# A change to a kernel

A Trainium2 kernel in Tile. Each change is traced through the code before it is run; then its result is given, and at the end why.

## The inputs

From the reference program:

~~~python
D_MODEL = 2048
BATCH = 1
SEQ = 256
DEPTH = 2
HEAD_DIM = 128
HA = 8
GA = 2
RA = HA // GA
HB = 8
WIN = 128
BLK = 128
GRID_W = 64
NA_KH = 8
NA_KW = 16
ROT_DIM = HEAD_DIM // 4
ROPE_THETA = 500000.0
D_FF = 5632
CONV_W = 3
EPS = 1e-6
NEG_INF = -1e30
QA_W = HA * HEAD_DIM
KA_W = GA * HEAD_DIM
QB_W = HB * HEAD_DIM
IN_SIZES = (QA_W, KA_W, KA_W, QB_W, QB_W, QB_W, D_MODEL, D_MODEL)
IN_COLS = QA_W + 2 * KA_W + 3 * QB_W + 2 * D_MODEL
kernel_name = "hybrid_window_gqa_neighbourhood_convffn_adaln"
_drawn_inputs = setup_inputs
def setup_inputs(seed: int = 0) -> dict:
    key = jax.random.key(seed)
    ks = jax.random.split(key, 22)
    def nrm(k, shape, scale):
        return jax.random.normal(k, shape, jnp.float32) * scale
    L, D = DEPTH, D_MODEL
    return {
        "x": nrm(ks[0], (BATCH, SEQ, D), 1.0),
        "c": nrm(ks[1], (BATCH, D), 1.0),
        "ada_w": nrm(ks[2], (L, D, 6 * D), 0.5 * D ** -0.5),
        "ada_b": nrm(ks[3], (L, 6 * D), 0.02),
        "norm_mix": 1.0 + nrm(ks[4], (L, D), 0.05),
        "norm_ffn": 1.0 + nrm(ks[5], (L, D), 0.05),
        "w_in": nrm(ks[6], (L, D, IN_COLS), D ** -0.5),
        "qn_a": 1.0 + nrm(ks[7], (L, HEAD_DIM), 0.05),
        "kn_a": 1.0 + nrm(ks[8], (L, HEAD_DIM), 0.05),
        "qn_b": 1.0 + nrm(ks[9], (L, HEAD_DIM), 0.05),
        "kn_b": 1.0 + nrm(ks[10], (L, HEAD_DIM), 0.05),
        "sink_a": nrm(ks[11], (L, HA), 1.0),
        "rel_bias_b": nrm(ks[12], (L, HB, 2 * NA_KH - 1, 2 * NA_KW - 1), 0.5),
        "w_proj_a": nrm(ks[13], (L, QA_W, D), QA_W ** -0.5),
        "w_proj_b": nrm(ks[14], (L, QB_W, D), QB_W ** -0.5),
        "w_out": nrm(ks[15], (L, D, D), D ** -0.5),
        "w_up": nrm(ks[16], (L, D, 2 * D_FF), D ** -0.5),
        "conv_w": nrm(ks[17], (L, CONV_W, 2 * D_FF), CONV_W ** -0.5),
        "conv_b": nrm(ks[18], (L, 2 * D_FF), 0.02),
        "w_down": nrm(ks[19], (L, D_FF, D), D_FF ** -0.5),
    }
def setup_inputs(seed=0):
    import zlib
    import numpy as np
    out = dict(_drawn_inputs(seed))
    spreads = {}
    factors = {'norm_mix': 8.0,
     'qn_a': 8.0,
     'kn_a': 8.0,
     'qn_b': 8.0,
     'kn_b': 8.0,
     'sink_a': 8.0,
     'conv_b': 7.016}
    for name, (base, spread) in spreads.items():
        noise = np.random.default_rng([zlib.crc32(name.encode()), seed]).standard_normal(out[name].shape)
        drawn = base * np.exp(spread * noise) if base else spread * noise
        out[name] = __import__('jax').numpy.asarray(drawn.astype(out[name].dtype))
    for name, factor in factors.items():
        out[name] = (out[name] * factor).astype(out[name].dtype)
    return out
~~~

## The kernel

This version passes the check below. Parts that the changes do not touch are left out, as marked.

~~~python
from collections import deque
from contextlib import ExitStack, nullcontext
import concourse.bass as bass
import concourse.tile as tile
from concourse import mybir
from concourse._compat import with_exitstack
from concourse.masks import make_identity
F32 = mybir.dt.float32
F32R = mybir.dt.float32r
AF = mybir.ActivationFunctionType
ALU = mybir.AluOpType
AX = mybir.AxisListType
P = 128
L = 2
D = 2048
S = 256
KC = D // P
HEAD = 128
HA, GA, HB = 8, 2, 8
ROT = HEAD // 4
HALF = ROT // 2
FF = 5632
FC = FF // P
EPS = 1e-6
# ... lines 25 to 38 stand in the diff
        parts.append(([range(a, e) for a, e in zip(at, ends)], range(gat, gend)))
        at, gat = ends, gend
    return parts
FIRST_TURN = 3
OUT_TURNS = [range(0, FIRST_TURN)] + [[mo] for mo in range(FIRST_TURN, KC)]
ADA_PLAN_0 = [(38, 32), (58, 48), (76, 66), (84, 70), (98, 80), (108, 80), (231, 143)]
ADA_PLAN_1 = [(8, 143), (76, 166), (84, 168), (99, 176), (108, 176), (128, 184), (142, 192)]
FIRST_RATE = [1.1, 0.85, 0.7]
ENDING = 15
WARM_IN = [8, 12, 6]
OWN = {2: "o", 3: "o", 4: "b1"}
AHEAD = 2
LATE = 3
BARE = [8, 12]
# ... lines 53 to 58 stand in the diff
ADA_ORDER = [i for part in ADA_ORDER for i in part]
def block_stream(l):
    seq = []
    bare = BARE[0] if l else 0
    if l:
        for kc in range(KC):
            seq += [("w_in", kc, GATE_A // P + mo) for mo in range(SIDE)]
        for mo in range(SIDE, bare):
            seq += [("w_in", kc, GATE_A // P + mo) for kc in range(KC)]
    for parts, gates in k_parts(l):
        for g, part in zip(QKV_GROUPS, parts):
            for kc in part:
                seq += [("w_in", kc, g // P + j) for j in range(4)]
        for mo in range(bare, KC):
            seq += [("w_in", kc, GATE_A // P + mo) for kc in gates]
    for mo in range(KC):
        seq += [("w_proj_a", kc, mo) for kc in range(HA)]
    for mo in range(KC):
        seq += [("w_in", kc, GATE_B // P + mo) for kc in range(KC)]
    for mo in range(KC):
        seq += [("w_proj_b", kc, mo) for kc in range(HB)]
    for mos in OUT_TURNS:
        seq += [("w_out", kc, mo) for kc in range(KC) for mo in mos]
    for gi, chunks in enumerate(FF_GROUPS):
        cols = [c + h * FC for c in chunks for h in range(2)]
        if gi == 0:
            for kc in range(KC):
                seq += [("w_up", kc, m) for m in cols[:SIDE]]
            cols = cols[SIDE:]
        for m in cols:
            seq += [("w_up", kc, m) for kc in range(KC)]
        for mos in OUT_TURNS:
            seq += [("w_down", kc, mo) for kc in chunks for mo in mos]
    return seq
OFF, ROW = 48, 64
STREAMS = [block_stream(l) for l in range(L)]
UB = 16
NU = len(STREAMS[0]) // UB
NA = len(ADA_ORDER)
@with_exitstack
def encoder(ctx: ExitStack, tc: tile.TileContext, a: dict, out: bass.AP):
    nc = tc.nc
    pool = lambda name, bufs, **kw: ctx.enter_context(tc.tile_pool(name=name, bufs=bufs, **kw))
    skips = []
    def skip(n, p=None):
        skips.append((p or pool(f"skip{len(skips)}", 1)).tile([P, n // 4], F32, name=f"skip{len(skips)}"))
        nc.vector.memset(skips[-1][:], 0.0)
    const = pool("const", 1)
    lay = pool("lay", 2)
    rawp = pool("raw", 4)
# ... lines 109 to 115 stand in the diff
    ident = const.tile([P, P], F32, name="ident")
    make_identity(nc, ident[:])
    mean = const.tile([P, 1], F32, name="mean")
    nc.vector.memset(mean[:], 1.0 / D)
    mhalf = const.tile([P, 8], F32, name="mhalf")
    nc.vector.memset(mhalf[:], -0.5)
    eps = const.tile([P, 1], F32, name="eps")
    nc.vector.memset(eps[:], EPS)
    def load(src, shape, name, p=const, **kw):
        t = p.tile(shape, F32, name=name, **kw)
        nc.sync.dma_start(t[:], src)
        return t
    cact = const.tile([P, D], F32, name="cact")
    nc.sync.dma_start(cact[:1], a["c"])
    one = sm.tile([1, P], F32, name="one", tag="one", bufs=1)
    nc.vector.memset(one[:], 1.0)
    for i in range(0, D, 512):
        cb = ax.tile([P, 512], F32, name="cb", tag="ax")
        nc.tensor.matmul(cb[:], one[:], cact[:1, i : i + 512], start=True, stop=True)
        nc.scalar.activation(out=cact[:, i : i + 512], in_=cb[:], func=AF.Silu)
    x = const.tile([P, KC, S], F32, name="x")
    skip(64, const)
    skip(224)
    sp = pool("s", 1)
    def place(tag, n, dt, name):
        return sp.tile([P, n, S], dt, name=name, tag=tag)
    def chunks_of(p, tag, room, name, n=None):
        n = n or room
        t = p.tile([P, room * 2 * S], F32R, name=name, tag=tag)
        at = [2 * S * k + (ROW - OFF if k == n - 1 < room - 1 else 0) for k in range(n)]
        return [t[:, i : i + 2 * S].rearrange("p (a s) -> p a s", a=2) for i in at]
    def led(name):
        t = hp.tile([P, KC * 2 * S + OFF], F32R, name=name, tag="h")
        at = [0] + [OFF + 2 * S * k for k in range(1, KC)]
        return [t[:, i : i + 2 * S].rearrange("p (a s) -> p a s", a=2) for i in at]
    def paired(dt, name):
        t = ev.tile([P, 2 * S + ROW], dt, name=name, tag="u", bufs=2)
        return t[:, ROW - OFF : ROW - OFF + 2 * S].rearrange("p (a s) -> p a s", a=2)
    mods, amods, nrms, done = {}, {}, {}, {0: 0, 1: 0}
    own = {}
    def ada(l):
        mod = lay.tile([P, 96], F32, name=f"mod{l}", tag="mod")
        ab = load(a["ab"][l], [P, 96], f"ab{l}", lay, tag="ab")
        nrm = load(a["nrm"][l], [P, 2, KC], f"nrm{l}", lay, tag="nrm")
        amod = lay.tile([P, 2, KC], F32, name=f"amod{l}", tag="amod")
        mods[l], amods[l] = mod, amod
        for n, i in enumerate(ADA_ORDER):
            if l == 0 and n in OWN:
# ... lines 164 to 167 left out
                raw = t[:, KC // 2 * k : KC // 2 * (k + 1)].rearrange("p k s -> p (k s)")
            else:
                raw = rawp.tile([P, D], F32, name=f"aw{l}_{n}", tag="raw")
# ... lines 171 to 175 left out
            part, kc = divmod(i, KC)
# ... lines 177 to 184 left out
    class Paced:
# ... lines 186 to 189 left out
        def add(self, gen, rate, late=0.0):
# ... lines 191 to 214 left out
    def unit(l, u):
        raw = rawp.tile([P, UB * P], F32, name=f"w{l}_{u}", tag="raw")
# ... lines 217 to 219 left out
        at = OFF if streamed else 0
# ... lines 221 to 229 left out
    def feature_block(ps, hl, j, act, first, last):
        hi, lo = hl[:, 0, j * P : (j + 1) * P], hl[:, 1, j * P : (j + 1) * P]
        out = ps[:, : act[0].shape[-1]]
        nc.tensor.matmul(out, hi, act[0], start=first, stop=False)
        nc.tensor.matmul(ps[:, :S], hi, act[1], start=False, stop=False)
        nc.tensor.matmul(out, lo, act[0], start=False, stop=last)
    class Stream:
        def __init__(self, l):
            self.l, self.u, self.at = l, 0, UB
            self.halves = None
            self.ahead = deque()
        def prefetch(self, n):
            for _ in range(n):
# ... lines 243 to 246 left out
        def next_block(self):
            if self.at == UB:
# ... lines 249 to 252 left out
                self.u, self.at = self.u + 1, 0
            j = self.at
            self.at += 1
            return self.halves[j // 8], j % 8
        def features(self, acts, evacs, late=None, at={}):
            pss = [mm.tile([P, 512], F32, name=f"ps{self.l}_{self.u}_{self.at}_{m}", tag="mm") for m in range(len(evacs))]
            for i, act in enumerate(acts):
                if late and i == len(acts) - LATE:
                    late()
                if i in at:
                    at[i]()
                for ps in pss:
                    hl, j = self.next_block()
                    feature_block(ps, hl, j, (act[:, 0], act[:, 1]) if not isinstance(act, tuple) else act, i == 0, i == len(acts) - 1)
                    if self.at == UB:
# ... lines 268 to 270 left out
        def tokens(self, h, kcs):
            pss = [mm.tile([P, 512], F32, name=f"ps{self.l}_{self.u}_t{t}", tag="mm") for t in range(2)]
            for kc in kcs:
                for _ in range(4):
                    hl, j = self.next_block()
                j -= 3
                hi, lo = hl[:, 0, j * P : (j + 4) * P], hl[:, 1, j * P : (j + 4) * P]
                for t, ps in enumerate(pss):
                    xh, xl = (h[kc][:, i, t * P : (t + 1) * P] for i in range(2))
                    nc.tensor.matmul(ps[:], xh, hi, start=kc == kcs[0], stop=False)
                    nc.tensor.matmul(ps[:], xh, lo, start=False, stop=False)
                    nc.tensor.matmul(ps[:], xl, hi, start=False, stop=kc == kcs[-1])
# ... lines 283 to 291 stand in the diff
            for _ in range(n):
                tc.keep_in_program_order(nc.tensor.matmul(ps[:, :P], ident[:], ident[:], start=True, stop=True))
    class Squares:
        def __init__(self, name):
# ... lines 296 to 302 stand in the diff
            if mo == KC - 1:
                self.last = sq
        def total(self, i, src):
            for t in range(2):
                tc.keep_in_program_order(
                    nc.tensor.matmul(self.ps[:, i, t : t + 1], src[:, t * P : (t + 1) * P], mean[:], start=True, stop=True)
                )
        def first(self):
            self.total(0, self.acc)
            self.head = sm.tile([P, 2], F32, name="nsa", tag="nsa")
            nc.vector.tensor_scalar(out=self.head[:], in0=self.ps[:, 0], scalar1=EPS, scalar2=None, op0=ALU.add)
    def rsqrt(dst, src, n, k):
        nc.vector.tensor_scalar(out=src, in0=src, scalar1=1.0 / n, scalar2=EPS, op0=ALU.mult, op1=ALU.add)
        nc.gpsimd.tensor_tensor(out=dst, in0=src, in1=mhalf[:, :k], op=ALU.pow)
    def spread(rs, warmth=0):
        rb = ax.tile([P, 512], F32, name="rb", tag="ax")
        for t in range(2):
            tc.keep_in_program_order(
                nc.tensor.transpose(rb[:, t * P : (t + 1) * P], rs[:, t : t + 1].broadcast_to([P, P]), ident[:])
            )
        warm(warmth)
        rbs = ev.tile([P, S], F32, name="rbs", tag="sqa", bufs=1)
        nc.scalar.copy(rbs[:], rb[:, :S])
        return rbs
    def roots(ss):
# ... lines 328 to 349 stand in the diff
            if w:
                n, homes = 4, ["a", "b0", "b1", "y0", "y1", "y2"]
            else:
                n, homes = 5, ["a", "b0", "b1"]
            self.half = 320 if w else 288
            self.chunks = []
            for tag in homes + ["qn"]:
                size, k = {"a": (12, n), "b": (12, n), "y": (4, 1), "q": (4, 1)}[tag[0]]
                home, kw = (at, {"bufs": 1}) if tag == "qn" else (sp, {})
                t = home.tile([P, size * S], F32R, name=f"bare{l}_{w}_{tag}", tag=tag, **kw)
                for i in range(k):
                    off = 2 * self.half * i + (0 if self.chunks else ROW - OFF)
                    c = t[:, off : off + 2 * self.half].rearrange("p (a s) -> p a s", a=2)
                    self.chunks.append((c[:, 0, : S + 2], c[:, 1, :S]))
            assert len(self.chunks) == KC
        def add(self, kc):
            need(self.l, 48 * self.w + 2 * kc + 2)
# ... lines 367 to 376 stand in the diff
            self.sums.total(1, self.sums.last)
            ss = sm.tile([P, 2], F32, name="nss", tag="nss")
            nc.vector.tensor_tensor(out=ss[:], in0=self.sums.head[:], in1=self.sums.ps[:, 1], op=ALU.add)
            self.rs = roots(ss)
        def roots(self):
            self.rbs = spread(self.rs)
            self.h = led(f"h{self.l}_{self.w}")
            self.steps = normed(self.l, self.w, self.h, self.rbs)
# ... lines 385 to 395 stand in the diff
        n = heads * HEAD
        ss = sm.tile([P, 8], F32, name="qss", tag="qss")
        for t, ps in enumerate(pss):
            sq = at.tile([P, 512], F32, name="qsq", tag="qsq", bufs=1)
            nc.scalar.activation(out=sq[:, :n], in_=ps[:, cols : cols + n], func=AF.Square)
            nc.vector.tensor_reduce(
                out=ss[:, t * heads : (t + 1) * heads], in_=sq[:, :n].rearrange("p (h d) -> p h d", d=HEAD), axis=AX.X, op=ALU.add
            )
        rs = sm.tile([P, 8], F32, name="qrs", tag="qrs")
        rsqrt(rs[:, : 2 * heads], ss[:, : 2 * heads], HEAD, 2 * heads)
        def norm():
            qn = at.tile([P, 2, 4, HEAD], F32, name="qn", tag="qn", bufs=1)
            for t, ps in enumerate(pss):
                nc.vector.tensor_tensor(
                    out=qn[:, t, :heads],
                    in0=ps[:, cols : cols + n].rearrange("p (h d) -> p h d", d=HEAD),
                    in1=rs[:, t * heads : (t + 1) * heads].unsqueeze(2).broadcast_to([P, heads, HEAD]),
                    op=ALU.mult,
                )
            if rot is not None:
                x1, x2 = qn[:, :, :heads, :HALF], qn[:, :, :heads, HALF:ROT]
                tab = [rot[:, i].unsqueeze(2).broadcast_to([P, 2, heads, HALF]) for i in range(4)]
                tm = []
                for i in range(2):
                    z = ev.tile([P, S], F32, name=f"rt{i}", tag="z")
                    z = z[:].rearrange("p (i t h d) -> p i t h d", i=2, t=2, h=4)
                    tm += [z[:, 0, :, :heads], z[:, 1, :, :heads]]
                for i, src in enumerate((x1, x2, x2, x1)):
                    nc.vector.tensor_tensor(out=tm[i], in0=src, in1=tab[i], op=ALU.mult)
                nc.vector.tensor_tensor(out=x1, in0=tm[0], in1=tm[1], op=ALU.subtract)
                nc.vector.tensor_tensor(out=x2, in0=tm[2], in1=tm[3], op=ALU.add)
            bg.defer(lambda: turn(qn))
        def turn(qn):
            for t in range(2):
                ps = ax.tile([P, 4, P], F32, name="qtp", tag="ax")
                for h in range(heads):
                    nc.tensor.transpose(ps[:, h], qn[:, t, h], ident[:])
                nc.scalar.activation(
                    out=dst[:, :, t * P : (t + 1) * P], in_=ps[:, :heads], func=AF.Identity, scale=gain
# ... lines 435 to 437 left out
    def attend(qT, kT, v, mask, scale, sink, o):
        sc = ax.tile([P, 2, S], F32, name="sc", tag="ax")
        for t in range(2):
            nc.tensor.matmul(sc[:, t], qT[:, t * P : (t + 1) * P], kT, start=True, stop=True)
        p = at.tile([P, 2, S], F32, name="p", tag="p")
        m = sm.tile([P, 2], F32, name="m", tag="m")
        for t in range(2):
            nc.vector.tensor_tensor_reduce(
                out=p[:, t], in0=sc[:, t], in1=mask[:, t], scale=scale, scalar=-3.0e38 if sink is None else sink,
                op0=ALU.add, op1=ALU.max, accum_out=m[:, t : t + 1],
            )
        nm = sm.tile([P, 2], F32, name="nm", tag="nm")
        nc.vector.tensor_scalar(out=nm[:], in0=m[:], scalar1=-1.0, scalar2=None, op0=ALU.mult)
        den = sm.tile([P, 2], F32, name="den", tag="den")
        for t in range(2):
            nc.scalar.activation(out=p[:, t], in_=p[:, t], func=AF.Exp, bias=nm[:, t : t + 1], accum_out=den[:, t : t + 1])
        if sink is not None:
            es = sm.tile([P, 2], F32, name="es", tag="es")
            nc.scalar.activation(out=es[:], in_=nm[:], func=AF.Exp, bias=sink)
            nc.vector.tensor_tensor(out=den[:], in0=den[:], in1=es[:], op=ALU.add)
        ri = sm.tile([P, 2], F32, name="ri", tag="ri")
        nc.vector.reciprocal(out=ri[:], in_=den[:])
# ... lines 460 to 465 stand in the diff
                nc.tensor.transpose(tp[:, k, t * P : (t + 1) * P], p[:, t, k * P : (k + 1) * P], ident[:])
        pT = at.tile([P, 2, S], F32, name="pT", tag="pT", bufs=1)
        nc.scalar.copy(pT[:], tp[:])
        yield
# ... lines 470 to 475 stand in the diff
    def urgent(yes):
        return tc.high_priority() if yes else nullcontext()
    def drain(gen):
        for _ in gen:
            pass
    gens = {0: ada(0), 1: ada(1)}
    def ada_all():
        yield from gens[0]
        yield from gens[1]
    adas = ada_all()
    def plan(l, u):
        corners = (ADA_PLAN_0, ADA_PLAN_1)[l]
        for (u0, n0), (u1, n1) in zip(corners, corners[1:]):
            if u0 <= u <= u1:
                while sum(done.values()) < n0 + (n1 - n0) * (u - u0) // (u1 - u0):
                    next(adas)
# ... lines 492 to 504 stand in the diff
    mean_sq = sm.tile([P, 2], F32, name="ms_in", tag="nsa")
    with tc.high_priority():
        acc = place("y0", 4, F32, "sq_in")
        for i in range(0, KC, 4):
            sq = acc if i == 0 else place(f"y{1 + i // 4 % 2}", 4, F32, f"sq_in{i}")
            if i // 4 % 2:
                nc.vector.tensor_tensor(out=sq[:], in0=x[:, i : i + 4], in1=x[:, i : i + 4], op=ALU.mult)
            else:
                nc.scalar.activation(out=sq[:], in_=x[:, i : i + 4], func=AF.Square)
            if i:
                nc.vector.tensor_tensor(out=acc[:], in0=acc[:], in1=sq[:], op=ALU.add)
        for n in (2, 1):
            nc.vector.tensor_tensor(out=acc[:, :n], in0=acc[:, :n], in1=acc[:, n : 2 * n], op=ALU.add)
        warm(WARM_IN[0])
        ps = ax.tile([P, 2], F32, name="ss_in", tag="ss", bufs=1)
        for t in range(2):
            tc.keep_in_program_order(
                nc.tensor.matmul(ps[:, t : t + 1], acc[:, 0, t * P : (t + 1) * P], mean[:], start=True, stop=True)
            )
# ... lines 524 to 532 stand in the diff
        sink = load(a["sink"][l], [P, HA], f"sink{l}", lay, tag="sink")
        cw = load(a["cw"][l], [P, 2 * FC, 4], f"cw{l}", lay, tag="cw", bufs=1)
        nc.vector.tensor_scalar(out=gains[:, 2:3], in0=gains[:, 2:3], scalar1=SCALE, scalar2=None, op0=ALU.mult)
        rots = []
        for w in range(2):
            rot = lay.tile([P, 4, 2, HALF], F32, name=f"rot{l}_{w}", tag=f"rot{w}")
            for i, (f, g) in enumerate(((0, 0), (1, 1), (0, 1), (1, 0))):
                nc.vector.tensor_tensor(
                    out=rot[:, i], in0=cs[:, f],
                    in1=rg[:, w, g * HALF : (g + 1) * HALF].unsqueeze(1).broadcast_to([P, 2, HALF]), op=ALU.mult,
                )
            rots.append(rot)
        return gains, sink, cw, rots
    for l in range(L):
        st = Stream(l) if l == 0 else nxt
        mod = mods.get(l)
# ... lines 549 to 558 stand in the diff
        ya = place("o", 16, F32, f"ya{l}")
# ... lines 560 to 567 stand in the diff
                st.features(bare.chunks, [bare_gate(mo)])
            bg.finish(bare.steps)
            h = bare.h
        packs = [place("a", 12, F32, f"packA{l}"), place("b0", 12, F32, f"packB{l}_0"), place("b1", 12, F32, f"packB{l}_1")]
        kTa, qTa = packs[0][:, 0:3:2], packs[0][:, 4:12]
        def va(k, g):
            return packs[0][:, 2 * k + 1, g * HEAD : (g + 1) * HEAD]
        ready, heads = [0], [0]
        oA, oB = [], []
        def head_a(i):
            g = i // (HA // GA)
            if i >= 6:
                oA.append(paired(F32R, f"oA{l}_{i}"))
            elif i % 2 == 0:
                o = place(("y0", "y1", "y2")[i // 2], 4, F32R, f"oA{l}_{i}")
                oA.extend((o[:, :2], o[:, 2:]))
            yield
            yield from attend(
                qTa[:, i], kTa[:, g], lambda k: va(k, g), tables[0], SCALE, sink[:, i : i + 1], lambda: oA[i],
            )
# ... lines 588 to 599 stand in the diff
                o = place("a", 12, F32R, f"oB{l}_{hb}")
                oB.extend(o[:, 2 * i : 2 * i + 2] for i in range(6))
            elif hb == 6:
                oB.extend(chunks_of(sp, "b0", 6, f"oB{l}_{hb}", 2))
            return oB[hb]
        def attention():
            todo = [(3, head_a, i) for i in range(HA)] + [(6 + 3 * (i // 4), head_b, i) for i in range(HB)]
            live = []
            while todo or live:
                for head in list(live):
                    if next(head, bg) is bg:
                        live.remove(head)
                        heads[0] += 1
                if todo and ready[0] >= todo[0][0]:
                    live.append(todo[0][1](todo[0][2]))
                    next(live[-1])
                    todo.pop(0)
                yield
        job = attention()
        def attended(n):
            while heads[0] < n:
                next(job)
# ... lines 622 to 628 stand in the diff
            if l == 0:
                bg.pace(job0, FIRST_RATE[pi])
            for g, part in enumerate(groups):
                have_h(part)
                pss = st.tokens(h, part)
                if pi == max(0, len(parts) - 2) and g == 0:
                    gains, sink, cw, rots = small(l)
                dst = packs[g // 3][:, 4 * (g % 3) : 4 * (g % 3) + 4]
                rows = dst.rearrange("p (t a) s -> p t (a s)", t=2)
                if not last or pi > 0:
                    for t, ps in enumerate(pss):
                        if pi == 0:
                            nc.scalar.copy(rows[:, t], ps[:])
                        else:
                            nc.vector.tensor_tensor(out=rows[:, t], in0=ps[:], in1=rows[:, t], op=ALU.add)
                    pss = [rows[:, t] for t in range(2)]
# ... lines 645 to 648 left out
                vcol = {0: GA * HEAD, 4: 0, 7: 0}.get(g)
                if vcol is not None and pi == 0:
                    for t in range(2):
                        nc.scalar.copy(rows[:, t, vcol:], pss[t][:, vcol:])
                if g == 0:
                    qk_rows(pss, GA, rots[1], gains[:, 1:2], kTa, have)
                elif g < 3:
                    qk_rows(pss, 4, rots[0], gains[:, 0:1], dst, have)
                elif vcol is None:
                    qk_rows(pss, 4, None, gains[:, 3:4] if g in (3, 6) else gains[:, 2:3], dst, have)
                else:
                    have()
                if g == 2:
                    bg.add(job, ATT[l])
            have_h(gates)
            for mo in range(BARE[0] if l else 0, KC):
                def gate_a(ps):
                    src = ps
                    if pi > 0:
# ... lines 668 to 681 stand in the diff
        for tag in ("y0", "y1", "y2"):
            t = place(tag, 4, F32, f"gb{l}_{tag}")
            gb += [t[:, i] for i in range(4)]
        for i in range(2):
            t = paired(F32, f"gb{l}_{i}")
# ... lines 687 to 693 stand in the diff
        bg.finish(job)
        merged = led(f"merged{l}")
# ... lines 696 to 704 stand in the diff
            nc.vector.scalar_tensor_tensor(out=x[:, mo], in0=ps, scalar=gt, in1=x[:, mo], op0=ALU.mult, op1=ALU.add)
        sums = Squares(f"ssm{l}")
        bare = Bare(l, 1, sums)
        need(l, 48)
        ms = merged
        def out_evac(mo):
            def evac(ps):
                residual(ps, mo, 2)
                sums.add(mo)
                bare.add(mo)
            return evac
        for mos in OUT_TURNS:
            end = mos[0] == KC - 1
# ... lines 718 to 721 left out
        def conv(ps, ch, u):
            w = cw[:, ch]
            nc.scalar.activation(out=u, in_=ps, func=AF.Identity, scale=w[:, 1:2], bias=w[:, 3:4])
            for j, to, of in ((0, slice(1, S), slice(0, S - 1)), (2, slice(0, S - 1), slice(1, S))):
                nc.vector.scalar_tensor_tensor(
                    out=u[:, to], in0=ps[:, of], scalar=w[:, j : j + 1], in1=u[:, to], op0=ALU.mult, op1=ALU.add
                )
        for gi, chunks in enumerate(FF_GROUPS):
            acts = []
            homes = [(tag, n) for tag, n in (("a", 12), ("b0", 12), ("b1", 12))] if gi % 2 else [("o", 16), ("y0", 4), ("y1", 4), ("y2", 4)]
            def act_of(c):
                while len(acts) <= c - chunks[0]:
                    tag, n = homes.pop(0)
                    acts.extend(chunks_of(sp, tag, n // 2, f"act{l}_{gi}_{tag}", min(n // 2, len(chunks) - len(acts))))
                return acts[c - chunks[0]]
            sil = {}
            def level(ps):
                if ps.shape[-1] == S:
                    return ps
                z, sh = bare.level(ps)
                nc.scalar.activation(out=z[:], in_=z[:], func=AF.Identity, bias=sh[:, :1])
                return z[:]
            def g_evac(ps, c):
                u = sil[c] = paired(F32, "u")
                conv(level(ps), c, u[:, 0])
                nc.scalar.activation(out=u[:, 0], in_=u[:, 0], func=AF.Silu)
            def v_evac(ps, c):
                u = sil.pop(c)
                conv(level(ps), FC + c, u[:, 1])
                nc.vector.tensor_tensor(out=u[:, 1], in0=u[:, 1], in1=u[:, 0], op=ALU.mult)
                split(act_of(c), u[:, 1])
# ... lines 753 to 755 left out
            for cs in sets:
                fns = [lambda p, e=e, c=c: e(p, c) for c in cs for e in (g_evac, v_evac)]
                src = bare.chunks if gi == 0 and cs[0] < BARE[1] // 2 else bare.h
# ... lines 759 to 791 left out
        if l < L - 1:
            bare = over
def kernel(**inputs):
# ... lines 795 to 800 left out
    for l in range(L):
        views = {m: inp[m][l].reshape(inp[m].shape[1] // P, P, -1, P) for m in mats}
        flat = ws[l]
        for i, (m, kc, mo) in enumerate(block_stream(l)):
# ... lines 805 to 808 left out
    one = np.ones((L, ROT), np.float32)
# ... lines 810 to 819 left out
    cs = np.stack([np.cos(ang), np.sin(ang)], 0).astype(np.float32).reshape(2, 2, P, HALF).transpose(2, 0, 1, 3)
    i = np.arange(S)
    maskA = np.where(np.abs(i[:, None] - i[None, :]) <= 128, 0.0, NEG).astype(np.float32)
    maskA = maskA.reshape(2, P, S).transpose(1, 0, 2)
    rows, col = i // GRID_W, i % GRID_W
# ... lines 825 to 828 left out
    bias = inp["rel_bias_b"][:, :, dr, dc]
    bias[:, :, ~seen] = np.float32(NEG)
    bias = bias.reshape(L, HB, 2, P, S).transpose(0, 1, 3, 2, 4)
# ... lines 832 to 855 left out
~~~

## The check

Each version is built for the chip and then run in the instruction-level simulator with its race detector on. The run must end, and the outputs must be finite and agree with the reference within bounds. A version can fail by a data race, a semaphore race, a deadlock, NaN or inf, wrong values, a read of memory that it has not written, or a refusal by the build. The simulator fills memory that was never written with NaN and refuses most reads of bytes that still belong to an earlier tile. Tile gives a tile its slot at its first write; tiles of one tag take their slots in the order in which the code first writes them, while other ready work may be reordered; a deadlock over slots is found when the kernel is built.

## Change 1, to the kernel above

~~~diff
--- before.py
+++ after.py
@@ -25,14 +25,23 @@
 NEG = -1e30
 SCALE = HEAD ** -0.5
 GRID_W, NA_KH, NA_KW = 64, 8, 16
+ROWS, BAND = S // GRID_W, NA_KW // 2
+BANDS = GRID_W // BAND
+EDGE = ROWS * BAND
+NEAR = P + EDGE
 QKV_GROUPS = [1024, 0, 512, 2560, 3584, 1536, 3072, 4096, 2048]
 GATE_A, GATE_B = 4608, 6656
 FF_SIZES = [14, 17, 13]
 FF_GROUPS = [list(range(sum(FF_SIZES[:i]), sum(FF_SIZES[: i + 1]))) for i in range(3)]
-K_ENDS = [
-    [([2, 2, 2, 3, 3, 4, 4, 4, 4], 6), ([8, 8, 9, 10, 10, 11, 10, 10, 12], 13), ([KC] * 9, KC)],
-    [([KC] * 9, KC)],
-]
+K_ENDS = [[([2, 2, 2, 3, 3, 4, 4, 4, 4], 6), ([8, 8, 9, 10, 10, 11, 10, 10, 12], 13), ([KC] * 9, KC)], [([KC] * 9, KC)]]
+def natural(z, own=True):
+    if own:
+        return z.rearrange("p (r b c) -> p r b c", r=ROWS, c=BAND)
+    return z.rearrange("p (b r c) -> p r b c", r=ROWS, c=BAND)
+def banded(z, own=True):
+    if own:
+        return z.rearrange("p (b r c) -> p b r c", r=ROWS, c=BAND)
+    return z.rearrange("p (r b c) -> p b r c", r=ROWS, c=BAND)
 def k_parts(l):
     parts, at, gat = [], [0] * len(QKV_GROUPS), 0
     for ends, gend in K_ENDS[l]:
@@ -53,6 +62,13 @@
 SIDE = 4
 SQUARES_AT, ROOTS_AT = 2, 6
 H_RATE = [2.7, 1.7]
+TANH = 0
+LAG = 1
+BIAS_ACT = 0
+XR = 2
+GAP = 0
+PB = 2
+RB = 3
 ATT = [1.288, 0.4]
 ATT_B = [0.21, 0.21]
 ADA_ORDER = [[p * KC + k for k in range(KC) for p in ps] for ps in ((0, 1), (2,), (3, 4), (5,))]
@@ -109,7 +125,7 @@
     hlp = pool("hl", 4)
     hp = pool("h", 1)
     ev = pool("ev", 3)
-    at = pool("at", 2)
+    at = pool("at", PB)
     sm = pool("sm", 3)
     mm = pool("mm", 4, space=bass.MemoryType.PSUM)
     ax = pool("ax", 3, space=bass.MemoryType.PSUM)
@@ -283,9 +299,25 @@
                 if self.at == UB:
                     self.tick()
             return pss
-    def split(dst, src):
-        nc.scalar.copy(dst[:, 0], src)
-        nc.vector.tensor_tensor(out=dst[:, 1], in0=src, in1=dst[:, 0].bitcast(F32), op=ALU.subtract)
+    def split(dst, src, scale=None):
+        if scale is None:
+            nc.scalar.copy(dst[:, 0], src)
+            nc.vector.tensor_tensor(out=dst[:, 1], in0=src, in1=dst[:, 0].bitcast(F32), op=ALU.subtract)
+            return
+        nc.scalar.activation(out=dst[:, 0], in_=src, func=AF.Identity, scale=scale)
+        nc.vector.scalar_tensor_tensor(
+            out=dst[:, 1], in0=src, scalar=scale, in1=dst[:, 0].bitcast(F32), op0=ALU.mult, op1=ALU.subtract
+        )
+    def half_tanh(dst, src, **kw):
+        if not TANH:
+            nc.scalar.activation(out=dst, in_=src, func=AF.Sigmoid, **kw)
+            return
+        nc.scalar.activation(out=dst, in_=src, func=AF.Tanh, scale=0.5, **kw)
+    def gated(dst, half, src):
+        if not TANH:
+            nc.vector.tensor_tensor(out=dst, in0=src, in1=half, op=ALU.mult)
+            return
+        nc.vector.scalar_tensor_tensor(out=dst, in0=half, scalar=1.0, in1=src, op0=ALU.add, op1=ALU.mult)
     def warm(n):
         if n:
             ps = ax.tile([P, 512], F32, name="warm", tag="ax")
@@ -296,7 +328,7 @@
             self.acc = ev.tile([P, S], F32, name="sqa", tag="sqa", bufs=1)
             self.ps = ax.tile([P, 2, 2], F32, name=name, tag="ss", bufs=1)
         def add(self, mo):
-            sq = self.acc if mo == 0 else ev.tile([P, S], F32, name="sq", tag="r")
+            sq = self.acc if mo == 0 else ev.tile([P, S], F32, name="sq", tag="r", bufs=RB)
             nc.scalar.activation(out=sq[:], in_=x[:, mo], func=AF.Square)
             if 0 < mo < KC - 1:
                 nc.vector.tensor_tensor(out=self.acc[:], in0=self.acc[:], in1=sq[:], op=ALU.add)
@@ -328,22 +360,40 @@
         rs = sm.tile([P, 2], F32, name="nrs", tag="nrs")
         nc.gpsimd.tensor_tensor(out=rs[:], in0=ss[:], in1=mhalf[:, :2], op=ALU.pow)
         return rs
-    def normed(l, w, h, rbs):
+    def normed(l, w, h, rbs, xrs=None):
         mod, amod = mods[l], amods[l]
         for kc in range(KC):
             t = ev.tile([P, S], F32, name="ht", tag="z")
             sh = mod[:, 3 * w * KC + kc : 3 * w * KC + kc + 1]
-            nc.vector.scalar_tensor_tensor(
-                out=t[:], in0=x[:, kc], scalar=amod[:, w, kc : kc + 1], in1=rbs[:], op0=ALU.mult, op1=ALU.mult
-            )
-            nc.scalar.activation(out=h[kc][:, 0], in_=t[:], func=AF.Identity, bias=sh)
-            nc.vector.scalar_tensor_tensor(
-                out=h[kc][:, 1], in0=t[:], scalar=sh, in1=h[kc][:, 0].bitcast(F32), op0=ALU.add, op1=ALU.subtract
-            )
+            gain = amod[:, w, kc : kc + 1]
+            if w == 0:
+                if xrs:
+                    src = xrs[kc]
+                else:
+                    src = t[:]
+                    nc.vector.tensor_tensor(out=banded(t[:]), in0=banded(x[:, kc], False), in1=banded(rbs[:], False), op=ALU.mult)
+                nc.scalar.activation(out=t[:], in_=src, func=AF.Identity, scale=gain, bias=sh)
+                split(h[kc], t[:])
+            else:
+                nc.vector.scalar_tensor_tensor(out=t[:], in0=x[:, kc], scalar=gain, in1=rbs[:], op0=ALU.mult, op1=ALU.mult)
+                nc.scalar.activation(out=h[kc][:, 0], in_=t[:], func=AF.Identity, bias=sh)
+                nc.vector.scalar_tensor_tensor(
+                    out=h[kc][:, 1], in0=t[:], scalar=sh, in1=h[kc][:, 0].bitcast(F32), op0=ALU.add, op1=ALU.subtract
+                )
             yield
     def first_h(h):
         rbs = spread(roots(mean_sq), WARM_IN[2])
-        yield from normed(0, 0, h, rbs)
+        homes = [place(tag, 4, F32, f"xr_{tag}") for tag in ("y0", "y1", "y2")] + [at.tile([P, 4, S], F32, name="xr_qn", tag="qn", bufs=1)]
+        xrs = [homes[kc // 4][:, kc % 4] for kc in range(KC)]
+        steps = normed(0, 0, h, rbs, xrs)
+        for kc in range(KC):
+            for k in range(XR) if kc == 0 else [kc + XR - 1]:
+                if k < KC:
+                    nc.vector.tensor_tensor(
+                        out=banded(xrs[k]), in0=banded(x[:, k], False), in1=banded(rbs[:], False), op=ALU.mult
+                    )
+            next(steps)
+            yield
     class Bare:
         def __init__(self, l, w, sums):
             self.l, self.w, self.sums = l, w, sums
@@ -367,10 +417,16 @@
             c, scale = self.chunks[kc], amods[self.l][:, self.w, kc : kc + 1]
             sh = mods[self.l][:, 3 * self.w * KC + kc : 3 * self.w * KC + kc + 1]
             hi, lo = c
-            nc.scalar.activation(out=hi[:, :S], in_=x[:, kc], func=AF.Identity, scale=scale)
-            nc.vector.scalar_tensor_tensor(
-                out=lo, in0=x[:, kc], scalar=scale, in1=hi[:, :S].bitcast(F32), op0=ALU.mult, op1=ALU.subtract
-            )
+            if self.w:
+                nc.scalar.activation(out=hi[:, :S], in_=x[:, kc], func=AF.Identity, scale=scale)
+                nc.vector.scalar_tensor_tensor(
+                    out=lo, in0=x[:, kc], scalar=scale, in1=hi[:, :S].bitcast(F32), op0=ALU.mult, op1=ALU.subtract
+                )
+            else:
+                z = ev.tile([P, S], F32, name="xs", tag="z")
+                nc.scalar.activation(out=banded(z[:]), in_=banded(x[:, kc], False), func=AF.Identity, scale=scale)
+                nc.scalar.copy(hi[:, :S], z[:])
+                nc.vector.tensor_tensor(out=lo, in0=z[:], in1=hi[:, :S].bitcast(F32), op=ALU.subtract)
             nc.scalar.copy(hi[:, S : S + 1], sh)
             nc.vector.tensor_tensor(out=hi[:, S + 1 :], in0=sh, in1=hi[:, S : S + 1].bitcast(F32), op=ALU.subtract)
         def squares(self):
@@ -385,11 +441,16 @@
             bg.add(self.steps, H_RATE[self.w])
         def at(self):
             return {SQUARES_AT: self.squares, ROOTS_AT: self.roots}
-        def level(self, ps):
+        def level(self, ps, scale=1.0):
             z = ev.tile([P, S], F32, name="lev", tag="z")
             sh = sm.tile([P, 3], F32, name="lsh", tag="lsh")
-            nc.scalar.activation(out=sh[:, 1:], in_=ps[:, S : S + 2], func=AF.Copy, accum_out=sh[:, :1])
-            nc.vector.tensor_tensor(out=z[:], in0=ps[:, :S], in1=self.rbs[:], op=ALU.mult)
+            nc.scalar.activation(out=sh[:, 1:], in_=ps[:, S : S + 2], func=AF.Copy, scale=scale, accum_out=sh[:, :1])
+            if self.w:
+                nc.vector.tensor_tensor(out=z[:], in0=ps[:, :S], in1=self.rbs[:], op=ALU.mult)
+            else:
+                nc.vector.tensor_tensor(
+                    out=banded(z[:]), in0=banded(ps[:, :S]), in1=banded(self.rbs[:], False), op=ALU.mult
+                )
             return z, sh
     def qk_rows(pss, heads, rot, gain, dst, then):
         cols = 0
@@ -460,6 +521,8 @@
         for t in range(2):
             nc.scalar.activation(out=p[:, t], in_=p[:, t], func=AF.Copy, scale=ri[:, t : t + 1])
         yield
+        for _ in range(GAP):
+            yield
         tp = ax.tile([P, 2, S], F32, name="tp", tag="ax")
         for k in range(2):
             for t in range(2):
@@ -470,6 +533,58 @@
         po = ax.tile([P, 512], F32, name="po", tag="ax")
         for k in range(2):
             nc.tensor.matmul(po[:, :S], v(k), pT[:, k], start=k == 0, stop=k == 1)
+        o = o()
+        nc.scalar.copy(o[:, 0], po[:, :S])
+        nc.vector.tensor_tensor(out=o[:, 1], in0=po[:, :S], in1=o[:, 0].bitcast(F32), op=ALU.subtract)
+    def attend_near(qT, kT, v, mask, o):
+        at_k = [0, S - NEAR]
+        sc = ax.tile([P, 2, S], F32, name="sc", tag="ax")
+        for t in range(2):
+            nc.tensor.matmul(
+                sc[:, t, :NEAR], qT[:, t * P : (t + 1) * P], kT[:, at_k[t] : at_k[t] + NEAR], start=True, stop=True
+            )
+        flat = at.tile([P, 2 * NEAR + P - EDGE], F32, name="p", tag="p")
+        nc.gpsimd.memset(flat[:, NEAR : P + NEAR - EDGE], 0.0)
+        p = [flat[:, t * (P + NEAR - EDGE) :][:, :NEAR] for t in range(2)]
+        m = sm.tile([P, 2], F32, name="m", tag="m")
+        for t in range(2):
+            nc.vector.tensor_tensor_reduce(
+                out=p[t], in0=sc[:, t, :NEAR], in1=mask[:, t], scale=1.0, scalar=-3.0e38,
+                op0=ALU.add, op1=ALU.max, accum_out=m[:, t : t + 1],
+            )
+        nm = sm.tile([P, 2], F32, name="nm", tag="nm")
+        nc.vector.tensor_scalar(out=nm[:], in0=m[:], scalar1=-1.0, scalar2=None, op0=ALU.mult)
+        den = sm.tile([P, 2], F32, name="den", tag="den")
+        for t in range(2):
+            nc.scalar.activation(
+                out=p[t], in_=p[t], func=AF.Exp, bias=nm[:, t : t + 1], accum_out=den[:, t : t + 1]
+            )
+        ri = sm.tile([P, 2], F32, name="ri", tag="ri")
+        nc.vector.reciprocal(out=ri[:], in_=den[:])
+        for t in range(2):
+            nc.scalar.activation(out=p[t], in_=p[t], func=AF.Copy, scale=ri[:, t : t + 1])
+        yield
+        for _ in range(GAP):
+            yield
+        tp = ax.tile([P, 512], F32, name="tp", tag="ax")
+        near = [slice(P // 2, P), slice(0, P // 2)]
+        for t in range(2):
+            k = P if t == 0 else NEAR
+            nc.tensor.transpose(tp[:, t * P : (t + 1) * P], p[t][:, t * EDGE : t * EDGE + P], ident[:])
+            nc.tensor.transpose(
+                tp[:, 2 * P + t * P // 2 : 2 * P + (t + 1) * P // 2], flat[near[t], k : k + P], ident[near[t], near[t]]
+            )
+        pT = at.tile([P, 2, S], F32, name="pT", tag="pT", bufs=1)
+        pT = pT[:].rearrange("p a s -> p (a s)")
+        nc.scalar.copy(pT[:, : 3 * P], tp[:, : 3 * P])
+        yield
+        po = ax.tile([P, 512], F32, name="po", tag="ax")
+        for t in range(2):
+            nc.tensor.matmul(po[:, t * P : (t + 1) * P], v(t), pT[:, t * P : (t + 1) * P], start=True, stop=False)
+            nc.tensor.matmul(
+                po[:, (t + 1) * P // 2 : (t + 2) * P // 2], v(1 - t), pT[:, 2 * P + t * P // 2 : 2 * P + (t + 1) * P // 2],
+                start=False, stop=True,
+            )
         o = o()
         nc.scalar.copy(o[:, 0], po[:, :S])
         nc.vector.tensor_tensor(out=o[:, 1], in0=po[:, :S], in1=o[:, 0].bitcast(F32), op=ALU.subtract)
@@ -492,13 +607,17 @@
     def need(l, n):
         while done[l] < n:
             next(adas)
+    hs_done = [0]
     def ada_and_h(steps):
         for kc in range(KC):
             while done[0] < 2 * kc + 1:
                 next(adas)
                 yield
             next(adas)
+            if LAG:
+                yield
             next(steps)
+            hs_done[0] = kc + 1
             yield
     for i in range(0, KC, 4):
         nc.sync.dma_start(x[:, i : i + 4], a["xT"][:, i : i + 4])
@@ -524,9 +643,23 @@
         warm(WARM_IN[1])
         nc.scalar.activation(out=mean_sq[:], in_=ps[:], func=AF.Identity, bias=eps[:])
     tables = []
+    PERM_BIAS = lambda o, i: nc.scalar.copy(o, i) if BIAS_ACT else nc.gpsimd.tensor_copy(o, i)
+    def by_bands(to, src):
+        for b in range(BANDS):
+            half, i = divmod(b * EDGE, P)
+            for h in range(2):
+                rows = src[h].rearrange("(r q) n -> r q n", r=ROWS // 2)[:, b * BAND : (b + 1) * BAND]
+                nc.sync.dma_start(to(half)[i + h * EDGE // 2 : i + (h + 1) * EDGE // 2], rows)
     def small(l):
         if l == 0:
-            tables.extend((load(a["maskA"], [P, 2, S], "maskA"), load(a["cs"], [P, 2, 2, HALF], "cs")))
+            mask, cs = const.tile([P, 2, S], F32, name="maskA"), const.tile([P, 2, 2, HALF], F32, name="cs")
+            raw = at.tile([P, 2, S], F32, name="mask_in", tag="p")
+            by_bands(lambda t: raw[:, t], a["maskA"].rearrange("p h s -> h p s"))
+            for f in range(2):
+                by_bands(lambda t: cs[:, f, t], a["cs"].rearrange("p f h d -> f h p d")[f])
+            for t in range(2):
+                nc.scalar.copy(banded(mask[:, t]), banded(raw[:, t], False))
+            tables.extend((mask, cs))
         cs = tables[1]
         gains = load(a["gains"][l], [P, 4], f"gains{l}", lay, tag="gains")
         rg = load(a["rg"][l], [P, 2, ROT], f"rg{l}", lay, tag="rg")
@@ -549,10 +682,10 @@
         if l == 0:
             h = led("h0_0")
             job0 = ada_and_h(first_h(h))
-            while done[0] < 2:
+            while hs_done[0] < 1:
                 next(job0)
             st.prefetch(1)
-            while done[0] < 2 * K_ENDS[0][0][0][0]:
+            while hs_done[0] < K_ENDS[0][0][0][0]:
                 next(job0)
             mod = mods[0]
             bg.add(job0, FIRST_RATE[0])
@@ -560,8 +693,8 @@
         if l:
             def bare_gate(mo):
                 def evac(ps):
-                    z, sh = bare.level(ps)
-                    nc.scalar.activation(out=ya[:, mo], in_=z[:], func=AF.Sigmoid, bias=sh[:, :1])
+                    z, sh = bare.level(ps, 0.5 if TANH else 1.0)
+                    half_tanh(ya[:, mo], z[:], bias=sh[:, :1])
                 return evac
             st.features(bare.chunks, [bare_gate(mo) for mo in range(SIDE)], at=bare.at())
             for mo in range(SIDE, BARE[0]):
@@ -588,12 +721,16 @@
         def head_b(hb):
             b, i = packs[1 + hb // 4], hb % 4
             v = b[:, 4:8].rearrange("p (t a) s -> p t (a s)", t=2)
-            bias = at.tile([P, 2, S], F32, name="bias", tag="bias", bufs=1)
-            nc.sync.dma_start(bias[:], a["bias"][l, hb])
+            raw = at.tile([P, 2, S], F32, name="bias_in", tag="biasr", bufs=1)
+            by_bands(lambda t: raw[:, t], a["bias"][l, hb].rearrange("p h k -> h p k"))
+            bias = at.tile([P, 2, NEAR], F32, name="bias", tag="bias", bufs=1)
+            for t in range(2):
+                PERM_BIAS(
+                    bias[:, t].rearrange("p (b r c) -> p b r c", r=ROWS, c=BAND), banded(raw[:, t], False)[:, t * (BANDS - 5) : t * (BANDS - 5) + 5]
+                )
             yield
-            yield from attend(
-                b[:, 8 + i], b[:, i], lambda k: v[:, k, i * HEAD : (i + 1) * HEAD], bias, 1.0, None,
-                lambda: oB_of(hb),
+            yield from attend_near(
+                b[:, 8 + i], b[:, i], lambda k: v[:, k, i * HEAD : (i + 1) * HEAD], bias, lambda: oB_of(hb),
             )
         def oB_of(hb):
             if hb == 0:
@@ -622,7 +759,7 @@
         hs = h
         parts = k_parts(l)
         def have_h(part):
-            while l == 0 and done[0] < 2 * part.stop:
+            while l == 0 and hs_done[0] < part.stop:
                 next(job0)
         for pi, (groups, gates) in enumerate(parts):
             last = pi == len(parts) - 1
@@ -668,14 +805,14 @@
                         nc.vector.tensor_tensor(out=ya[:, mo], in0=ps, in1=ya[:, mo], op=ALU.add)
                         src = ya[:, mo]
                     if last:
-                        nc.scalar.activation(out=ya[:, mo], in_=src, func=AF.Sigmoid)
+                        half_tanh(ya[:, mo], src)
                     elif pi == 0:
                         nc.scalar.copy(ya[:, mo], ps)
                 st.features([hs[k] for k in gates], [gate_a])
         attended(HA)
         for mo in range(KC):
             def proj_a(ps):
-                nc.vector.tensor_tensor(out=ya[:, mo], in0=ps, in1=ya[:, mo], op=ALU.mult)
+                gated(ya[:, mo], ya[:, mo], ps)
             st.features(oA, [proj_a])
         bg.pace(job, ATT_B[l])
         gb = []
@@ -687,7 +824,7 @@
             gb += [t[:, 0], t[:, 1]]
         def gate_b(mo):
             def evac(ps):
-                nc.scalar.activation(out=gb[mo], in_=ps, func=AF.Sigmoid)
+                half_tanh(gb[mo], ps)
             return evac
         for mo in range(KC):
             st.features(hs, [gate_b(mo)])
@@ -696,9 +833,11 @@
         for mo in range(KC):
             def merge(ps):
                 z = ev.tile([P, S], F32, name="m", tag="z")
-                nc.vector.tensor_tensor(out=z[:], in0=ps, in1=gb[mo], op=ALU.mult)
+                gated(z[:], gb[mo], ps)
                 nc.vector.tensor_tensor(out=z[:], in0=z[:], in1=ya[:, mo], op=ALU.add)
-                split(merged[mo], z[:])
+                hi, lo = (natural(merged[mo][:, i]) for i in range(2))
+                nc.scalar.copy(hi, natural(z[:], False))
+                nc.vector.tensor_tensor(out=lo, in0=natural(z[:], False), in1=hi.bitcast(F32), op=ALU.subtract)
             st.features(oB, [merge])
         def residual(ps, mo, part):
             gt = mod[:, part * KC + mo : part * KC + mo + 1]
~~~

### Trace

1. Hunks in order.
- Constants: ROWS=4, BAND=8, BANDS=8, EDGE=32, NEAR=160; views `natural`, `banded`.
- Knobs TANH=0, LAG=1, BIAS_ACT=0, XR=2, GAP=0, PB=2, RB=3; `at` keeps 2 bufs, tag "r" keeps 3.
- `split` gains an unused scale; `half_tanh` and `gated` reduce to the old Sigmoid and mult.
- `normed` w=0 writes h in banded token order; `first_h` stages xrs in y0, y1, y2, qn.
- `Bare.add` and `level` for w=0 permute via tag "z".
- `attend_near`: tags "ax", "p", "pT"; GpSimd memset.
- `hs_done` replaces `done[0]` in the pacing loops.
- `by_bands`; `small` builds permuted mask (through tag "p") and cs.
- `head_b`: tag "biasr", bias [P,2,160], GpSimd copy.
- `merge` permutes back to natural order.

2. Permutation. Natural token = r·64+b·8+c; banded = b·32+r·8+c. `banded(x, False)` views natural memory as (b,r,c) and `banded(t)` views banded memory the same way, so they pair. In `merge`, `natural(merged)` is natural memory as (r,b,c) and `natural(z, False)` is banded memory as (r,b,c). `rbs` stays natural and is read with False in `normed`, `first_h`, `level`. Each access pattern has three free dims. Consistent.

3. `by_bands`. src[h] holds natural tokens h·128+p, split as r=2, q=64, so grid row 2h+r, column q. b=0: half 0, i=0, partitions 0..15 (h=0) and 16..31 (h=1). b=5: divmod(160,128)=(1,32), partitions 32..47, 48..63. b=7: (1,96), up to 127. Partition = (b%4)·32+(2h+r)·8+c, the banded index. Destination [16,n], source [2,8,n]: equal counts, different rank; on whether the builder accepts this the Trainium skill does not say. All 128 partitions of both halves get written. cs: `"p f h d -> f h p d"` then `cs[:, f, t]`, matching the [P,f,t,HALF] layout `rot` reads. Mask columns are permuted by the scalar copy. Attention A is fully permuted on both sides.

4. Is NEAR=160 enough? The lines forming `seen` are left out. With NA_KW=16 on width 64, a window start clipped to [0,48] gives query columns 0..31 keys up to 23+15=38, bands 0..4, keys 0..159; columns 32..63 start at 24, bands 3..7, keys 96..255. `at_k=[0,96]`, bias slices t=0 bands 0..4, t=1 `t*(BANDS-5)`=3 to 7. They agree with kT slices. The GpSimd copy is SBUF to SBUF, legal.

5. `flat`: width 320+96=416. p[0]=0..159, memset 160..255, p[1]=256..415 (stride P+NEAR−EDGE=256). Every column is written. The memset is the tile's first write and takes the slot; 1664 B is below the 2048 B of tag "p".

6. Transposes. t=0 main: p[0][:,0:128], keys 0..127, into tp 0..127. t=1 main: p[1][:,32:160], keys 128..255, into tp 128..255. t=0 near: flat[64:128, 128:256] = keys 128..159 then 96 zeros, into tp 256..319; row j pairs with key 128+j of v(1). Correct. t=1 near: flat[0:64, 160:288] = 96 zeros then keys 96..127, into tp 320..383; row j pairs with key j of v(0). Correct. Queries omitted: t=0 partitions 0..63 are columns 0..15, windows end at 22; t=1 partitions 64..127 are columns 48..63, windows start at 40. Their edge weights are exp of NEG, zero, and nothing is lost.

7. po accumulation, one bank. The Trainium skill, "PSUM — Partial Sum Buffer", states a start matmul clears the written bits of the whole bank, not data. t=0: start writes 0..127; second adds into 64..127 (bits set). t=1: start clears bits, writes 128..255; second adds into 128..191 (set). Columns 0..127 are finished before that clear. pT slices 256..319 and 320..383 match. `pT[:, :384]` is copied from tp columns all written. Values are right.

8. Row tiles in tp. The four transposes write one tile, [P,512] fp32, one bank. Their stationary or moving operands start at partitions: 0 (K=128), 64 (K=64, `ident[64:128,64:128]`), 0 (K=128), 0 (K=64). The Trainium skill, "TensorE: Matmul & The Clock Gate", says the row tile follows the operands' start partition and that distinct row groups run concurrently. The PSUM page warns that different row tiles must not access one bank at once and that software must order them. Tile gives two TensorE instructions queue order only, which does not suffice across row tiles. Question: are two writes from different row tiles in this bank unordered? The near transpose at t=0 is row tile 64..127; the near transpose at t=1 is row tile 0..63, same 64-row tiling mode, same bank, all four quadrants (output has 128 partitions). In program order the full-array t=1 main transpose stands between them; it uses both row halves, which on the array separates the two. No semaphore separates them, however. Also the t=0 near tile (rows 64..127) directly follows and precedes writes of tile position (0,0). The hazard is real on the printed lines but depends on order; it stays open as a possible bank conflict.

9. Pacing. With LAG=1 a yield sits between `next(adas)` and `next(steps)`; the loops now test `hs_done`, set after `next(steps)`, so h[kc] is traced before `tokens` reads it. After `next(adas)` done reaches 2kc+2 as before. The lines writing amod are left out.

10. xrs. kc=0 writes k=0,1; kc=7 writes k=8; kc=14 writes k=15; kc=15 writes none. Each xrs[kc] is written before step kc reads it. Slots: y0 first holds `acc`, read by the ss_in matmul before `rbs` exists; y1, y2 hold `sq`, finished too. Later users: qn and oA come in the last part. `have_h` before g=0 of the last part demands part.stop=16, so all reads of xr_qn are traced before `qn`. OWN uses "o" and "b1", not y. No cycle. In `normed` w=0 without xrs, `t` is updated in place with identical patterns.

11. `small`: `raw` in tag "p" is released after the mask copies, traced at pi=1, before any head. `Bare.add` w=0 takes a "z" tile, three bufs, released by its own subtract. `level` scale=1.0 immediate on Copy changes nothing. "biasr" bufs=1 is freed by the GpSimd copies, bias by the reduce of the prior head; head order keeps this acyclic since head_b's first `next` follows the earlier head's advance in `live`.

12. Space: +2048 B biasr, bias 2048→1280 B, net +1280 B per partition. The total cannot be formed. PSUM tags unchanged.

13. Weighing. Indices, written bytes, accumulation and slots close in steps 2–11. The one open item is step 8: 64-row transposes at start partitions 64 and 0 sharing the tp bank. The full-array transpose `p[t][:, t*EDGE : t*EDGE+P]` of t=1 separates them in program order, but only queue order stands there. The likeliest first failure is a PSUM bank conflict in the first head_b; a pass remains plausible if the interleaved order is kept.

Verdict before the run: it fails with a data race (chance of passing: 46 in 100).

### Result

The version failed with a data race.

~~~text
PsumBankConflict: PSUM bank conflict (core 0): PE WRITE(tp_3100) and the earlier PE WRITE(tp_3100) both use PSUM bank 6, partitions 0-31, and nothing orders them: the earlier instruction is PE instruction #1826 and engine PE is only synchronized with PE instructions through #1778. PSUM collision: two Tensor Engine matmuls from different row tiles (stationary operands at SBUF partitions 64 and 0, tiling mode 64x128) write the same PSUM bank quadrant (partitions 0-127 and 0-127) without ordering. The PE array runs different row tiles of one tiling mode concurrently; on trn2 this is NRT error 1004 (PSUM_COLLISION) at 4 or more fp32 columns per matmul and silently wrong sums at 1-2 columns.
Prior Instruction I-3102 :  PE Matmult wait:S[Pool_49]>=13 out=[dt.float32@tp_3100_set+256:[[512, 128], [1, 64]]] in=[dt.float32@ident_85_set+8256:[[128, 64], [1, 64]], dt.float32@p_2974_set+26752:[[416, 64], [1, 128]]] start_tensor_calc=True stop_tensor_calc=True is_transpose=True tile_size=(64, 128) tile_position=(64, 0) 
Current Instruction I-3104 :  PE Matmult out=[dt.float32@tp_3100_set+320:[[512, 128], [1, 64]]] in=[dt.float32@ident_85_set:[[128, 64], [1, 64]], dt.float32@p_2974_set+160:[[416, 64], [1, 128]]] start_tensor_calc=True stop_tensor_calc=True is_transpose=True tile_size=(64, 128) tile_position=(0, 0)  update:S[PE_49]+=16
~~~

## Trying a fix

Step 8 found it: tp_3100+256 (I-3102, stationary partition 64) and tp_3100+320 (I-3104, partition 0) are the near transposes, both tiling mode 64x128, in bank 6. A repair must remove the row tiles; contracting all 128 partitions against 64 identity columns needs no second bank.

~~~diff
--- before.py
+++ after.py
@@ -572,6 +572,6 @@
             k = P if t == 0 else NEAR
             nc.tensor.transpose(tp[:, t * P : (t + 1) * P], p[t][:, t * EDGE : t * EDGE + P], ident[:])
-            nc.tensor.transpose(
-                tp[:, 2 * P + t * P // 2 : 2 * P + (t + 1) * P // 2], flat[near[t], k : k + P], ident[near[t], near[t]]
+            nc.tensor.matmul(
+                tp[:, 2 * P + t * P // 2 : 2 * P + (t + 1) * P // 2], flat[:, k : k + P], ident[:, near[t]], start=True, stop=True
             )
         pT = at.tile([P, 2, S], F32, name="pT", tag="pT", bufs=1)
~~~

All four writes to `tp` now have a 128-partition stationary operand, so no row tiles remain, and queue order suffices. The product selects the same 64 query rows; the other rows of `flat` are written and finite, so multiplying them by zero adds nothing. Space and slots are unchanged. Remaining risks are rounding in an ordinary fp32 product and a later fault hidden until now, such as the overlapping groups in `po` or the permuted tables. Chance of passing: 82 in 100.

The patched version passed the check.

The pass confirms that giving both edge writes a 128-partition contraction removes the conflict; the patched version was not run on a chip. It is a cure: no row tile is left, and no order was added. It gives up the 64-row tiles and transpose mode for the edge blocks. "A repair must remove the row tiles" is too strong: a second `tag="ax"` tile for one edge block would put the writes in separate banks.

## Why change 1 failed

The rule stands in the Trainium skill, "PSUM — Partial Sum Buffer": writes from different row tiles of one tiling mode must not overlap in one bank × quadrant, whatever the columns, and software must order them. Before the change, `attend` packed its four transposes into one bank with `ident[:]` and full-height operands, so queue order sufficed.

That page measures error 1004 from 4 fp32 columns, and these writes have 64. The changed version was not run on a chip, so whether the full-height transpose coded between the pair keeps them apart there is not known.

The trace in hindsight. Step 8 decided it, naming the pair, the shared bank and the rule.

Step 8 erred in "depends on order", as did step 13 in "a pass remains plausible if the interleaved order is kept". The check asks for synchronization across row tiles and gave the transpose coded between them no credit. That this transpose "separates the two" was a guess.

Step 4 guessed the left-out `seen` lines, and step 9 lacked the `amod` writes. The patched version's pass bears out both, in the simulator only, and settles step 3's doubt about DMA rank. Steps 7 and 12 hold, and no second fault appeared.

To carry over. When a change slices a matmul's or transpose's operands to start at different partitions, list each instruction's row tile and output bank. Two row tiles of one tiling mode writing the same bank × quadrant need separate banks or quadrants, a wait or an explicit drain between the writes, or operands that no longer lie on different row tiles, such as full-height ones; disjoint columns and queue order do not suffice.
